# A change to a kernel

A Trainium2 kernel in raw Bass. Each change is traced through the code before it is run; then its result is given, and at the end why.

## The inputs

From the reference program:

~~~python
D_MODEL = 1024
BATCH = 1
SEQ = 1024
DEPTH = 2
GRID_W = 64
CTX_LEN = 256
N_EVEN = (DEPTH + 1) // 2
N_ODD = DEPTH // 2
NORM_EPS = 1e-6
CONV_WIDTH = D_MODEL // 2
CONV_TAPS = 3
RWKV_HEAD = 64
RWKV_HEADS = (D_MODEL // 2) // RWKV_HEAD
RWKV_WIDTH = RWKV_HEADS * RWKV_HEAD
DECAY_LORA = 64
ICLR_LORA = 64
RWKV_GN_EPS = 64e-5
A_COLS = 4 * CONV_WIDTH
RWKV_SHIFT_COLS = 3 * RWKV_WIDTH + DECAY_LORA + ICLR_LORA
RWKV_SPLITS = (RWKV_WIDTH, 2 * RWKV_WIDTH, 3 * RWKV_WIDTH, 3 * RWKV_WIDTH + DECAY_LORA)
EV_PROJ = A_COLS + RWKV_SHIFT_COLS + RWKV_WIDTH
EV_MIX = CONV_WIDTH + RWKV_WIDTH
MLA_HEADS = 8
QK_NOPE = 128
QK_ROPE = 64
V_HEAD = 128
Q_LORA = 384
KV_LORA = 256
MLA_WIDTH = MLA_HEADS * V_HEAD
Z_OFF = Q_LORA + KV_LORA + QK_ROPE
OD_PROJ = Z_OFF + MLA_WIDTH
SM_SCALE = (QK_NOPE + QK_ROPE) ** -0.5
ROPE_THETA = 10000.0
ROPE_PAIRS = QK_ROPE // 4
Q_BLOCK = 128
_first_inputs = first_inputs
_narrow_inputs = first_inputs
DEPTH_2 = 1
MIX_WIDTH = D_MODEL
def setup_inputs(seed=0):
    out = dict(first_inputs(seed))
    for name, value in second_inputs(seed + 1).items():
        if name != "x":
            out[name + "_2"] = value
    return out
def setup_inputs(seed=0):
    import zlib
    import numpy as np
    out = dict(_drawn_inputs(seed))
    spreads = {}
    factors = {}
    for name, (base, spread) in spreads.items():
        noise = np.random.default_rng([zlib.crc32(name.encode()), seed]).standard_normal(out[name].shape)
        drawn = base * np.exp(spread * noise) if base else spread * noise
        out[name] = jnp.asarray(drawn.astype(out[name].dtype))
    for name, factor in factors.items():
        out[name] = (out[name] * factor).astype(out[name].dtype)
    return out
~~~

## The kernel

This version passes the check below. Parts that the changes do not touch are left out, as marked.

~~~python
from contextlib import ExitStack
import concourse.bass as bass
from concourse import mybir
import numpy as np
F32 = mybir.dt.float32
F32R = mybir.dt.float32r
ALU = mybir.AluOpType
ACT = mybir.ActivationFunctionType
AX = mybir.AxisListType.X
P = 128
BANK = 512
D = 1024
# ... lines 13 to 19 left out
CH = 64
# ... lines 21 to 34 left out
    at, plan = 0, {}
# ... lines 36 to 56 left out
    ring.tiles = tiles
# ... lines 58 to 76 left out
    at, n = COL[name]
# ... lines 78 to 105 left out
def phase_start(g, x, ring, late):
    nc = g.nc
    NP, NW = FIRST_PAIRS, 5
# ... lines 109 to 112 left out
    done, rowed, turned, placed, biased = (g.sem(f"ada_{x}") for x in ("done", "rows_copied", "turned", "placed", "biased"))
    squares, sums, logs, rs_ready, normed = (g.sem(f"start_{x}") for x in ("squares", "sums", "logs", "rs", "normed"))
    scb, sc, prod = late.scb, late.sc, late.prod
    with ExitStack() as ctx:
# ... lines 117 to 121 left out
        acc = ctx.enter_context(nc.psum_tensor("ada_ps", [2, NP * P], F32))
        back = ctx.enter_context(nc.psum_tensor("ada_back", [P, BANK], F32))
        ps = ctx.enter_context(nc.psum_tensor("start_ps", [P, 3, BANK], F32))
        late_acc = ctx.enter_context(nc.psum_tensor("late_ps", [2, BANK], F32))
# ... lines 126 to 130 left out
        with nc.Block() as block:
# ... lines 132 to 231 left out
            def _(dve):
# ... lines 233 to 239 left out
                def norm(i):
                    o, n = GROUPS[i]
                    dve.wait_ge(rs_ready, i + 1)
                    for k in range(0, KD, 4):
                        xk = x[:, k:k + 4, o:o + n]
                        nc.vector.tensor_tensor(xk, xk, rs[:, o:o + n].unsqueeze(1).broadcast_to([P, 4, n]), ALU.mult).then_inc(normed, 1)
# ... lines 246 to 271 left out
def phase_even_inputs(g, h, x_rows, ring, late):
# ... lines 273 to 277 left out
    at = {(KIND[n], nth[n]): n for n in range(N)}
# ... lines 279 to 281 left out
    tables, done = (g.sem(f"ev_{x}") for x in ("tables", "done"))
    full, high, low = (g.sem(f"ev_{x}") for x in ("full_rows", "high_rows", "low_rows"))
    rowed, turned, placed, biased = (g.sem(f"late_{x}") for x in ("rows_copied", "turned", "placed", "biased"))
    ready, scaled, shift_in, both, mixed, tanh = (g.sem(f"ev_{x}") for x in ("ready", "scaled", "shift_in", "both", "mixed", "tanh"))
# ... lines 286 to 297 left out
    with ExitStack() as ctx:
        def sb(name, shape, dt=F32):
            return ctx.enter_context(nc.sbuf_tensor(f"ev_{name}", shape, dt))
# ... lines 301 to 307 left out
        ps = ctx.enter_context(nc.psum_tensor("ev_ps", [P, 2, NG, BANK], F32))
        aux = [ctx.enter_context(nc.psum_tensor(f"ev_aux{x}", [P, BANK], F32)) for x in range(2)]
# ... lines 310 to 312 left out
        with nc.Block() as block:
# ... lines 314 to 352 left out
            def _(pe):
# ... lines 354 to 384 left out
                def late_tiles(first, last):
                    for j in range(first, last):
# ... lines 387 to 670 left out
                    clamp(p, 2)
                    dve.wait_ge(rs, p + 1)
                    stt(out=kk[:], in0=mk[:], scalar=kk1024[:, p:p + 1], in1=L[:], op0=ALU.mult, op1=ALU.mult).then_inc(kk_done, 1)
                    decay(p, 0)
                    directed(p, 0)
                    shift("v", p)
                    decay(p, 1)
                    n = at["gc", p]
                    dve.wait_ge(u_out, NG * (p + 1))
                    for b, (o, m) in enumerate(GROUPS):
                        q = seg_of[b][1]
                        dve.wait_ge(done, NG * n + b + 1)
                        tt(pad[:, q:q + m], ps[:, n % 2, b, 0:m], res[:, o:o + m], ALU.mult).then_inc(cu, 1)
                    dve.wait_ge(cu, NG * (p + 1))
                    wc = [col(g, "conv_w", 4 * tap + p) for tap in range(3)]
                    ts(tmp[:], pad[:, 0:W_], wc[0], None, ALU.mult).then_inc(y, 1)
                    for tap in (1, 2):
                        dve.wait_ge(y, 3 * p + tap)
                        stt(out=tmp[:], in0=pad[:, tap:tap + W_], scalar=wc[tap], in1=tmp[:], op0=ALU.mult, op1=ALU.add).then_inc(y, 1)
                    directed(p, 1)
                    tt(t1[:], kd[:, 0], kd[:, 1], ALU.add).then_inc(ksum, 1)
                    dve.wait_ge(ksum, p + 1)
                    stt(out=t1[:], in0=t1[:], scalar=col(g, "r_k", p), in1=mr[:], op0=ALU.mult, op1=ALU.mult).then_inc(rksum, 1)
                    n = at["gb", p]
                    dve.wait_ge(y, 3 * p + 3)
                    for b, (o, m) in enumerate(GROUPS):
                        q = seg_of[b][1]
                        dve.wait_ge(done, NG * n + b + 1)
                        tt(res[:, o:o + m], ps[:, n % 2, b, 0:m], tmp[:, q - 1:q - 1 + m], ALU.mult).then_inc(byb, 1)
                    dve.wait_ge(z_out, NG * (p + 1))
                    dve.wait_ge(byb, NG * (p + 1))
                    tt(res[:], res[:], tmp[:, 0:T], ALU.mult).then_inc(gated, 1)
                    for c, (o, m) in enumerate(CH3):
                        dve.wait_ge(bon_mm, 3 * p + c + 1)
                        tt(t1[:, o:o + m], aux[c % 2][:, 0:m], mv[:, o:o + m], ALU.mult).then_inc(bon_out, 1)
        close_ring(g, ring)
        g.live += [*late.loaded, late.even, late.odd]
LEVELS = (2, 4, 8, 16)
@phase
def phase_scan(g):
    nc = g.nc
    NL = len(LEVELS)
    NB = T // P
# ... lines 714 to 721 stand in the diff
    yst = {(d, b): g.sem(f"sc_stored{d}{b}") for d in range(2) for b in range(2)}
    levels_ready = g.sem("sc_level_masks")
    consts, zeroed = g.sem("sc_consts"), g.sem("sc_zeroed")
    def done(eng, x, d, n, r=None):
        k = reps.get(x, 1)
        eng.wait_ge(S[x, d], n * k + (k if r is None else r + 1))
    def first_token(d, n):
        if d == 0:
            return P * n
        return P * (NBC - 1 - n) if n < NBC else CTX + P * (NB - 1 - n)
    HEADS = [(p, h) for h in range(2) for p in range(4)]
    ORDER = [(0, 1), (1, 0)]
    half = lambda x: slice(64 * x, 64 * x + 64)
    with ExitStack() as ctx:
        def sb(name, shape):
            return ctx.enter_context(nc.sbuf_tensor(f"sc_{name}", shape, F32))
        ar, bk, vt = sb("ar", [P, 3, 2, 4, 2, P]), sb("bk", [P, 2, 2, 4, 2, P]), sb("vt", [P, 2, 2, 4, P])
        mB, mK = sb("mB", [P, 2, 2, 8, 2, CH]), sb("mK", [P, 2, 2, 8, 2, CH])
# ... lines 740 to 745 stand in the diff
        lmh = sb("lm_halves", [P, 2, NL, CH])
        lm, hm, am, eye = sb("lm", [P, 2, NL, 32]), sb("hm", [P, CH]), sb("am", [P, 2]), sb("eye", [P, 32])
        bA, bB, bC, bD = ([ctx.enter_context(nc.psum_tensor(f"sc_b{x}{d}", [P, BANK], F32)) for d in range(2)] for x in "ABCD")
        with nc.Block() as block:
            @block.sync
            def _(sp):
                def load(n):
                    for d in range(2):
                        at = first_token(d, n)
                        if n >= 3:
                            done(sp, "YS", d, n - 3)
                        sp.dma_start(ar[:, n % 3, d].rearrange("c p k t -> c (p k) t"),
                                     g.arT[d].rearrange("c p k t -> c (p k) t")[:, :, at:at + P]).then_inc(ld[d, n % 2], 16)
                        if n >= 2:
                            done(sp, "trBK", d, n - 2)
                        sp.dma_start(bk[:, n % 2, d].rearrange("c p k t -> c (p k) t"),
                                     g.bkT[d].rearrange("c p k t -> c (p k) t")[:, :, at:at + P]).then_inc(ld[d, n % 2], 16)
                        sp.dma_start(vt[:, n % 2, d], g.vT[:, :, at:at + P]).then_inc(ld[d, n % 2], 16)
                def store(n):
                    for d in range(2):
                        at = first_token(d, n)
                        done(sp, "y", d, n)
                        sp.dma_start(g.yT[d][:, :, at:at + P], y[:, n % 2, d]).then_inc(yst[d, n % 2], 16)
                load(0)
                for dst, src in ((m1, "m1"), (mx, "mx"), (lm, "lm"), (hm, "hm"), (am, "am"), (eye, "eye32")):
                    sp.dma_start(dst[:], g.ins[src]).then_inc(consts, 16)
                load(1)
                for n in range(NB + 1):
                    if n >= 1:
                        store(n - 1)
                    if n + 2 < NB:
                        load(n + 2)
                for d in range(2):
                    for b in range(2):
                        sp.wait_ge(yst[d, b], 16 * (NB // 2))
            @block.tensor
            def _(pe):
                mm = nc.tensor.matmul
                def settle():
                    pe.nop(nofuse=True)
                def gram(n, x):
                    for d in range(2):
                        if x == 0:
                            pe.wait_ge(ld[d, n % 2], 48 * (n // 2 + 1))
                            if n:
                                done(pe, "Pev", d, n - 1)
                                done(pe, "zf", d, n - 1)
                        else:
                            done(pe, "mB", d, n)
                        settle()
                        for p in range(4):
                            for q in range(2):
                                for h in range(2):
                                    r, c = half(h), half(q)
                                    last = mm((bA, bB)[h][d][c, 128 * p:128 * p + 128], bk[r, n % 2, d, p, x, c], ar[r, n % 3, d, p, :, c],
                                              start=True, stop=True)
                        last.then_inc(S[("gB", "gK")[x], d], 2)
                def turn_v(n):
                    for d in range(2):
                        done(pe, "mK", d, n, 0)
                        for p in range(4):
                            last = nc.tensor.transpose(bA[d][:, 128 * p:128 * p + 128], vt[:, n % 2, d, p], g.ident[:])
                        last.then_inc(S["trV", d], 1)
                def turn_bk(n, x):
                    for d in range(2):
                        if x == 0:
                            done(pe, "mK", d, n, 1)
                        else:
                            done(pe, "Vev", d, n)
                        for p in range(4):
                            last = nc.tensor.transpose((bB, bA)[x][d][:, 128 * p:128 * p + 128], bk[:, n % 2, d, p, x], g.ident[:])
                        last.then_inc(S["trBK", d], 1)
                def mask_v(n):
                    for d in range(2):
                        done(pe, "Vev", d, n)
                        done(pe, "BKev", d, n, 0)
                        settle()
                        for j, (p, h) in enumerate(HEADS):
                            for q in range(2):
                                c = half(q)
                                last = mm(bB[d][c, 64 * j:64 * j + 64], mK[c, n % 2, d, j, 0],
                                          V[c, n % 2, d, 128 * p + 64 * h:128 * p + 64 * h + 64], start=True, stop=True)
                        last.then_inc(S["MV", d], 1)
                def level_p(n, l):
                    for d in range(2):
                        done(pe, "X", d, n, l)
                        if l == 0:
                            done(pe, "BKev", d, n, 1)
                            done(pe, "blocks", d, n)
# ... lines 835 to 853 stand in the diff
                        done(pe, "X", d, n, NL)
                        settle()
                        a, o = (0, 1) if d == 0 else (1, 0)
                        for j in range(8):
                            for q in range(2):
                                ra, ro = 64 * q + 32 * a, 64 * q + 32 * o
                                last = mm(bA[d][ro:ro + 32, 32 * j:32 * j + 32], mB[ra:ra + 32, n % 2, d, j, 0, 32 * o:32 * o + 32],
                                          X[ra:ra + 32, d, j], start=True, stop=True, tile_position=(ra, ro))
                        last.then_inc(S["lastP", d], 1)
                def last_z(n):
                    for d in range(2):
                        done(pe, "Pev", d, n)
                        settle()
                        a, o = (0, 1) if d == 0 else (1, 0)
                        for j in range(8):
                            for q in range(2):
                                ra, ro = 64 * q + 32 * a, 64 * q + 32 * o
                                last = mm(bB[d][ra:ra + 32, 32 * j:32 * j + 32], P5[ro:ro + 32, d, j], Z[ro:ro + 32, d, j],
                                          start=True, stop=True, tile_position=(ro, ra))
                        last.then_inc(S["lastZ", d], 1)
                def state_w(n, e):
                    if n or e:
                        m, f = (n, 0) if e else (n - 1, 1)
                        for d in range(2):
                            done(pe, "snew", d, m, f)
                            done(pe, "y1", d, m, f)
                            done(pe, "y", d, m, f)
                    else:
                        pe.wait_ge(zeroed, 1)
                    settle()
                    for p in range(4):
                        for h in range(2):
                            for d in range(2):
                                o, c = 256 * h + 64 * p, half(ORDER[d][e])
                                last = mm((bC, bD)[h][d][c, o:o + 64], ar[half(h), n % 3, d, p, 0, c], St[half(h), d, p], start=True, stop=True)
                                if p == 3 and h == 1:
                                    last.then_inc(S["W", d], 1)
                def state_u(n, e):
                    for d in range(2):
                        done(pe, "Wev", d, n, 2 * e + 1)
                        if e == 0:
                            done(pe, "zf", d, n)
                    settle()
                    for j in range(8):
                        for d in range(2):
                            o, c = slice(64 * j, 64 * j + 64), half(ORDER[d][e])
                            last = mm(bC[d][c, o], Zf[c, n % 2, d, j], W[c, d, o], start=True, stop=True)
                            if j == 7:
                                last.then_inc(S["U", d], 1)
                def state_ys(n, e):
                    b = n % 2
                    for d in range(2):
                        done(pe, "Uev", d, n, e)
                    settle()
                    for p in range(4):
                        for x in (2, 3, 0, 1):
                            for h in range(2):
                                for d in range(2):
                                    c, r, j = half(ORDER[d][e]), half(h), 4 * h + p
                                    o, ov = half(j), half(2 * p + h)
                                    at = 64 * p + (256 if x >= 2 else 0)
                                    lhs, rhs = ((U[c, d, o], mB[c, b, d, j, 1]), (V[c, b, d, ov], mK[c, b, d, j, 1]),
                                                (Bt[c, b, d, 0, ov], U[c, d, o]), (Bt[c, b, d, 1, ov], V[c, b, d, ov]))[x]
                                    mm(bD[d][r, at:at + 64], lhs, rhs, start=x % 2 == 0, stop=x % 2 == 1)
                    for p in range(4):
                        for h in range(2):
                            for d in range(2):
                                c, r = half(ORDER[d][e]), half(h)
                                last = mm(bC[d][r, 64 * p:64 * p + 64], St[r, d, p], ar[r, n % 3, d, p, 1, c], start=True, stop=True)
                                if p == 3 and h == 1:
                                    last.then_inc(S["YS", d], 1)
                pe.wait_ge(consts, 96)
                for n in range(NB + 1):
                    new, old = n < NB, n >= 1
                    if new:
                        gram(n, 0)
                    if old:
                        state_w(n - 1, 0)
                    if new:
                        gram(n, 1)
                    if old:
                        state_u(n - 1, 0)
                    if new:
                        turn_v(n)
                        turn_bk(n, 0)
                    if old:
                        state_ys(n - 1, 0)
                    if new:
                        turn_bk(n, 1)
                        mask_v(n)
                        level_p(n, 0)
                    if old:
                        state_w(n - 1, 1)
                    if new:
                        level_z(n, 0)
                        level_p(n, 1)
                    if old:
                        state_u(n - 1, 1)
                    if new:
                        level_z(n, 1)
                        level_p(n, 2)
                    if old:
                        state_ys(n - 1, 1)
                    if new:
                        level_z(n, 2)
                        level_p(n, 3)
                        level_z(n, 3)
                        last_p(n)
                        last_z(n)
            @block.gpsimd
            def _(pool):
                pool.wait_ge(consts, 96)
                for n in range(NB):
                    for d in range(2):
                        done(pool, "mB", d, n)
                        if n:
                            done(pool, "P", d, n - 1, NL - 1)
                        nc.gpsimd.tensor_tensor(mD[:, d], mB[:, n % 2, d, :, 0], hm[:].unsqueeze(1).broadcast_to([P, 8, CH]),
                                                ALU.mult).then_inc(S["blocks", d], 1)
            @block.vector
            def _(dve):
                tt, stt = nc.vector.tensor_tensor, nc.vector.scalar_tensor_tensor
                flat = lambda t: t.rearrange("s j c -> s (j c)")
                def masked(n, x, h):
                    for d in range(2):
                        done(dve, ("gB", "gK")[x], d, n, h)
                        tt((mB, mK)[x][:, n % 2, d, 4 * h:4 * h + 4].rearrange("s j k t -> s j (k t)"),
                           (bA, bB)[h][d][:].rearrange("s (j c) -> s j c", j=4),
                           m1[:, d].rearrange("s k t -> s (k t)").unsqueeze(1).broadcast_to([P, 4, 2 * CH]),
                           ALU.mult).then_inc(S[("mB", "mK")[x], d], 1)
                def base(n):
                    for d in range(2):
                        done(dve, "diag", d, n)
                        tt(Z[:, d], dg[:, d], mx[:, d, 1].unsqueeze(1).broadcast_to([P, 8, 32]), ALU.mult).then_inc(S["z0", d], 1)
                    for d in range(2):
                        done(dve, "z0", d, n)
                        tt(Z[:, d], Z[:, d], eye[:].unsqueeze(1).broadcast_to([P, 8, 32]), ALU.add).then_inc(S["Zbase", d], 1)
                    for d in range(2):
                        done(dve, "Zbase", d, n)
                        nc.vector.transpose(flat(X[:, d]), flat(Z[:, d])).then_inc(S["X", d], 1)
                def level_mask(n, l):
                    for d in range(2):
                        done(dve, "P", d, n, l)
                        tt(Pm[:, d].rearrange("s j (a c) -> s j a c", a=2),
                           bA[d][:, 0:256].rearrange("s (j c) -> s j c", j=8).unsqueeze(2).broadcast_to([P, 8, 2, 32]),
                           lmh[:, d, l].rearrange("s (a c) -> s a c", a=2).unsqueeze(1).broadcast_to([P, 8, 2, 32]),
                           ALU.mult).then_inc(S["Pm", d], 1)
                def level_add(n, l):
                    for d in range(2):
                        done(dve, "Z", d, n, l)
                        tt(flat(Z[:, d]), flat(Z[:, d]), bB[d][:, 0:256], ALU.add).then_inc(S["Zadd", d], 1)
                        done(dve, "Zadd", d, n, l)
                        nc.vector.transpose(flat(X[:, d]), flat(Z[:, d])).then_inc(S["X", d], 1)
                def inverse_diagonal(n):
                    for d in range(2):
                        tt(Zf[:, n % 2, d].rearrange("s j (a c) -> s j a c", a=2), Z[:, d].unsqueeze(2).broadcast_to([P, 8, 2, 32]),
                           hm[:].rearrange("s (a c) -> s a c", a=2).unsqueeze(1).broadcast_to([P, 8, 2, 32]), ALU.mult).then_inc(S["zdiag", d], 1)
                def inverse_corner(n):
                    for d in range(2):
                        o = 32 * (1 - d)
                        done(dve, "zdiag", d, n)
                        done(dve, "lastZ", d, n)
                        z = Zf[:, n % 2, d, :, o:o + 32]
                        stt(out=z, in0=bB[d][:, 0:256].rearrange("s (j c) -> s j c", j=8), scalar=am[:, d:d + 1], in1=z,
                            op0=ALU.mult, op1=ALU.add).then_inc(S["zf", d], 1)
                def state_w(n, e):
                    for d in range(2):
                        c = half(ORDER[d][e])
                        done(dve, "W", d, n, e)
                        if e == 0:
                            done(dve, "MVev", d, n)
                        for h in range(2):
                            o = slice(256 * h, 256 * h + 256)
                            tt(W[c, d, o], (bC, bD)[h][d][c, o], MV[c, n % 2, d, o], ALU.add).then_inc(S["Wev", d], 1)
                def state_s(n, e):
                    for d in range(2):
                        done(dve, "YS", d, n, e)
                        tt(tmp[:, d].rearrange("c p i -> c (p i)"), St[:, d].rearrange("c p i -> c (p i)"),
                           bD[d][:, 256:512], ALU.add).then_inc(S["stmp", d], 1)
                    for d in range(2):
                        pc = g.PC[:, d, first_token(d, n) // CH + ORDER[d][e]]
                        done(dve, "stmp", d, n, e)
                        tt(St[:, d], tmp[:, d], pc.unsqueeze(2).broadcast_to([P, 4, CH]), ALU.mult).then_inc(S["snew", d], 1)
                def output(n, e):
                    for d in range(2):
                        yq = y[:, n % 2, d, :, half(ORDER[d][e])]
                        done(dve, "y1", d, n, e)
                        tt(yq, bD[d][:, 0:256].rearrange("c (p t) -> c p t", p=4), yq, ALU.add).then_inc(S["y", d], 1)
                nc.vector.memset(St[:], 0.0).then_inc(zeroed, 1)
                dve.wait_ge(consts, 96)
                for d in range(2):
                    tt(lmh[:, d].rearrange("s l (a c) -> s l a c", a=2), lm[:, d].unsqueeze(2).broadcast_to([P, NL, 2, 32]),
                       hm[:].rearrange("s (a c) -> s a c", a=2).unsqueeze(1).broadcast_to([P, NL, 2, 32]), ALU.mult).then_inc(levels_ready, 1)
                dve.wait_ge(levels_ready, 2)
                for n in range(NB + 1):
                    new, old = n < NB, n >= 1
                    if new:
                        masked(n, 0, 0)
                        masked(n, 0, 1)
                    if old:
                        state_w(n - 1, 0)
                    if new:
# ... lines 1056 to 1058 left out
                    if old:
                        state_s(n - 1, 0)
                        output(n - 1, 0)
                    if new:
                        level_mask(n, 0)
                    if old:
                        state_w(n - 1, 1)
                    if new:
                        level_add(n, 0)
                        level_mask(n, 1)
                        level_add(n, 1)
                        level_mask(n, 2)
                    if old:
                        state_s(n - 1, 1)
                    if new:
                        level_add(n, 2)
                    if old:
                        output(n - 1, 1)
                    if new:
                        level_mask(n, 3)
                        level_add(n, 3)
                        inverse_diagonal(n)
                        inverse_corner(n)
            @block.scalar
            def _(act):
                cp = lambda o, i: nc.scalar.activation(o, i, ACT.Copy)
                def diagonal(n):
                    for d in range(2):
                        done(act, "mB", d, n)
                        if n:
                            done(act, "z0", d, n - 1)
                        for c in range(4):
                            k, a = slice(32 * c, 32 * c + 32), 32 * (c % 2)
                            cp(dg[k, d], mB[k, n % 2, d, :, 0, a:a + 32]).then_inc(S["diag", d], 1)
                def turned_v(n):
                    for d in range(2):
                        done(act, "trV", d, n)
                        cp(V[:, n % 2, d], bA[d][:]).then_inc(S["Vev", d], 1)
                def turned_bk(n, x):
                    for d in range(2):
                        done(act, "trBK", d, n, x)
                        cp(Bt[:, n % 2, d, x], (bB, bA)[x][d][:]).then_inc(S["BKev", d], 1)
                def masked_v(n):
# ... lines 1102 to 1107 stand in the diff
                        cp(P5[:, d].rearrange("s j c -> s (j c)"), bA[d][:, 0:256]).then_inc(S["Pev", d], 1)
                def state_u(n, e):
                    for d in range(2):
                        c = half(ORDER[d][e])
                        done(act, "U", d, n, e)
                        cp(U[c, d], bC[d][c]).then_inc(S["Uev", d], 1)
                def output(n, e):
                    for d in range(2):
                        done(act, "YS", d, n, e)
                        if e == 0 and n >= 2:
                            act.wait_ge(yst[d, n % 2], 16 * (n // 2))
                        cp(y[:, n % 2, d, :, half(ORDER[d][e])], bC[d][:, 0:256].rearrange("c (p t) -> c p t", p=4)).then_inc(S["y1", d], 1)
                for n in range(NB + 1):
                    new, old = n < NB, n >= 1
                    if new:
                        diagonal(n)
                    if old:
                        state_u(n - 1, 0)
                    if new:
                        turned_v(n)
                        turned_bk(n, 0)
                    if old:
                        output(n - 1, 0)
# ... lines 1131 to 1140 stand in the diff
    nc = g.nc
    hi, lo = mix
    loaded = [g.sem(f"eg_loaded{p}") for p in range(4)]
    extra = [g.sem(f"eg_extra{p}") for p in range(4)]
    conv_in = [g.sem(f"eg_conv_in{j}") for j in range(2)]
    ysum, mean, cen, sq, var, logs, rs = (g.sem(f"eg_{x}") for x in ("ysum", "mean", "centred", "squares", "var", "logs", "rs"))
    normed, plus, gated = (g.sem(f"eg_{x}") for x in ("normed", "plus", "gated"))
    conv_hi, conv_lo, y_hi, y_lo = (g.sem(f"eg_{x}") for x in ("conv_hi", "conv_lo", "y_hi", "y_lo"))
    with ExitStack() as ctx:
        tin = ctx.enter_context(nc.sbuf_tensor("eg_in", [P, 4, 4, T], F32))
        conv = ctx.enter_context(nc.sbuf_tensor("eg_conv", [P, 2, T], F32))
        sqb = ctx.enter_context(nc.sbuf_tensor("eg_sq", [P, 2, T], F32))
        ps = [ctx.enter_context(nc.psum_tensor(f"eg_ps{j}", [P, 3 * BANK], F32)) for j in range(2)]
        tok = [(o, min(BANK, T - o)) for o in range(0, T, BANK)]
        with nc.Block() as block:
            @block.sync
            def _(sp):
                for p in range(4):
                    sp.dma_start(tin[:, p, 0], g.yT[0, :, p]).then_inc(loaded[p], 16)
                    sp.dma_start(tin[:, p, 1], g.yT[1, :, p]).then_inc(loaded[p], 16)
            @block.gpsimd
            def _(pool):
                for p in range(4):
                    if p >= 2:
                        pool.wait_ge(conv_lo, p - 1)
                    pool.dma_start(conv[:, p % 2], g.mixT[p]).then_inc(conv_in[p % 2], 16)
                    pool.dma_start(tin[:, p, 2], g.bonT[p]).then_inc(extra[p], 16)
                    pool.dma_start(tin[:, p, 3], g.zbT[p]).then_inc(extra[p], 16)
                load_tile(pool, ring, 0)
                low_of_tile(nc, pool, ring, 0)
                load_tile(pool, ring, 1)
            @block.tensor
            def _(pe):
                def mean_of(p):
                    pe.wait_ge(ysum, p + 1)
                    if p:
                        pe.wait_ge(cen, p)
                    for o, w in tok:
                        mm = nc.tensor.matmul(ps[0][:, o:o + w], g.ones64[:], tin[:, p, 0, o:o + w], start=True, stop=True)
                    mm.then_inc(mean, 1)
                def variance_of(p):
                    pe.wait_ge(sq, p + 1)
                    if p:
# ... lines 1184 to 1267 left out
def phase_even_out(g, mix, xs, ssum, gate, scale, ring, a0):
# ... lines 1269 to 1272 left out
    done, added = (g.sem(f"eo_{x}") for x in ("done", "added"))
    xs_hi, xs_lo, squared, summed = (g.sem(f"eo_{x}") for x in ("xs_hi", "xs_lo", "squared", "summed"))
    with ExitStack() as ctx:
        def sb(name, shape, dt=F32):
            return ctx.enter_context(nc.sbuf_tensor(f"eo_{name}", shape, dt))
        x, sq = sb("x", [P, 2, T]), sb("sq", [P, T])
        ps = ctx.enter_context(nc.psum_tensor("eo_ps", [P, 2, NG, BANK], F32))
# ... lines 1280 to 1351 left out
def phase_odd_inputs(g, xs, rs, shift, ql, kl, kr, ring, a0):
# ... lines 1353 to 1364 left out
    done, scaled, biased = (g.sem(f"oi_{x}") for x in ("done", "scaled", "biased"))
    sh_hi, sh_lo, offsets, sums, logs, rs_ready = (g.sem(f"oi_{x}") for x in ("shift_hi", "shift_lo", "offsets", "sums", "logs", "rs"))
# ... lines 1367 to 1371 left out
    with ExitStack() as ctx:
        def sb(name, shape, dt=F32):
            return ctx.enter_context(nc.sbuf_tensor(f"oi_{name}", shape, dt))
# ... lines 1375 to 1377 left out
        ps = ctx.enter_context(nc.psum_tensor("oi_ps", [P, 2, 3, BANK], F32))
        aux = [ctx.enter_context(nc.psum_tensor(f"oi_aux{x}", [P, BANK], F32)) for x in range(2)]
# ... lines 1380 to 1551 left out
def phase_odd_heads(g, ql, kl, kr):
    nc = g.nc
    NP, NR, NO = 3, 4, 6
# ... lines 1555 to 1569 left out
    proj, raws, sqs, sums, logs, rss = (g.sem(f"oh_{x}") for x in ("proj", "raw", "squares", "sums", "logs", "rs"))
    normed, rots, cosd, sind, out_dve, out_act = (g.sem(f"oh_{x}") for x in ("normed", "rotated", "cos", "sin", "out_dve", "out_act"))
    stored = [g.sem(f"oh_stored{j}") for j in range(NO)]
    with ExitStack() as ctx:
        def sb(name, shape, dt=F32):
            return ctx.enter_context(nc.sbuf_tensor(f"oh_{name}", shape, dt))
        W = {x: [sb(f"{x}_hi", shape, F32R), sb(f"{x}_lo", shape, F32R), sb(f"{x}_raw", shape)]
# ... lines 1577 to 1581 left out
        pp = ctx.enter_context(nc.psum_tensor("oh_pp", [P, NP, BANK], F32))
        sp_ = ctx.enter_context(nc.psum_tensor("oh_sp", [P, 2, BANK], F32))
        rp = ctx.enter_context(nc.psum_tensor("oh_rp", [P, 2, BANK], F32))
# ... lines 1585 to 1591 left out
        with nc.Block() as block:
# ... lines 1593 to 1615 left out
            def _(pe):
                def project(u):
# ... lines 1618 to 1620 left out
                    if at >= NP:
                        last = [v for v in range(u) if projected(v)][at - NP]
                        if normal(last):
                            pe.wait_ge(sqs, upto(last + 1, normal))
                        else:
                            pe.wait_ge(out_act, last + 1 - upto(last + 1, normal))
# ... lines 1627 to 1752 left out
def phase_diff_attention(g, mix):
# ... lines 1754 to 1760 left out
    NE, NP, LAST = 3, 3, N + 6
# ... lines 1762 to 1768 left out
    sq_done, sums, logs, roots, normed, mix_hi, mix_lo, y_hi, y_lo = (
        g.sem(f"da_{x}") for x in ("squares", "sums", "logs", "roots", "normed", "mix_hi", "mix_lo", "y_hi", "y_lo"))
    hi, lo = mix
    with ExitStack() as ctx:
        def sb(name, shape, dt=F32):
            return ctx.enter_context(nc.sbuf_tensor(f"da_{name}", shape, dt))
# ... lines 1775 to 1779 left out
        big = ctx.enter_context(nc.psum_tensor("da_big", [P, 2, 2 * BANK], F32))
        small = ctx.enter_context(nc.psum_tensor("da_small", [P, 2, BANK], F32))
        tr = ctx.enter_context(nc.psum_tensor("da_tr", [P, BANK], F32))
        po = ctx.enter_context(nc.psum_tensor("da_o", [P, BANK], F32))
# ... lines 1784 to 1993 left out
def phase_second_out(g, mix, h, ops, ssum, raw, ring, a0):
# ... lines 1995 to 1998 left out
    done, added = (g.sem(f"so_{x}") for x in ("done", "added"))
# ... lines 2000 to 2003 left out
    with ExitStack() as ctx:
        def sb(name, shape, dt=F32):
            return ctx.enter_context(nc.sbuf_tensor(f"so_{name}", shape, dt))
        x, sq = sb("x", [P, 2, LAT]), sb("sq", [P, LAT])
        ps = ctx.enter_context(nc.psum_tensor("so_ps", [P, 2, NG, BANK], F32))
# ... lines 2009 to 2105 left out
def phase_odd_out(g, mix, xs, ssum, ring, a0):
# ... lines 2107 to 2110 left out
    done, added = (g.sem(f"oo_{x}") for x in ("done", "added"))
    xs_hi, xs_lo, squared, summed = (g.sem(f"oo_{x}") for x in ("xs_hi", "xs_lo", "squared", "summed"))
    gate = g.mod[:, 2 * (24 + 16):2 * (24 + 24)].rearrange("p (k s) -> p k s", s=2)[:, :, 0]
    with ExitStack() as ctx:
        def sb(name, shape, dt=F32):
            return ctx.enter_context(nc.sbuf_tensor(f"oo_{name}", shape, dt))
        x, sq = sb("x", [P, 2, LAT]), sb("sq", [P, LAT])
        ps = ctx.enter_context(nc.psum_tensor("oo_ps", [P, 2, NG, BANK], F32))
# ... lines 2119 to 2187 left out
def phase_mixer_inputs(g, xs, rs, ring, a0):
# ... lines 2189 to 2198 left out
    NP, NR, NO = 3, 3, 4
# ... lines 2200 to 2203 left out
    S = {x: g.sem(f"mi_{x}") for x in (
        "v_hi", "v_lo", "tables", "gates_w", "padded", "row_sums", "row_logs", "col_sums", "col_logs", "rs", "rs_col",
        "proj", "evac", "squares", "sums", "logs", "roots", "summand", "rotated", "tables_w", "cos", "sin", "out_dve", "out_act", "weights",
        "e", "u1", "um1", "den", "recden", "lnu", "kahan", "eq", "sp", "w8", "tiny_ready",
        "conv", "ga", "gx", "sig_a", "sig_x", "tanh", "a", "igx", "a2", "m2", "lnm", "mult", "u", "h", "gelu", "gated", "ysq", "ysum",
        "ysums", "ylogs", "yrs", "ynorm")}
# ... lines 2210 to 2218 left out
    with ExitStack() as ctx:
        def sb(name, shape, dt=F32):
            return ctx.enter_context(nc.sbuf_tensor(f"mi_{name}", shape, dt))
# ... lines 2222 to 2229 left out
        pp = ctx.enter_context(nc.psum_tensor("mi_pp", [P, NP, BANK], F32))
        sp_ = ctx.enter_context(nc.psum_tensor("mi_sp", [P, 2, BANK], F32))
        gp = ctx.enter_context(nc.psum_tensor("mi_gp", [P, 2, BANK], F32))
        rp = ctx.enter_context(nc.psum_tensor("mi_rp", [P, BANK], F32))
# ... lines 2234 to 2309 left out
                    nc.tensor.matmul(sp_[:, h % 2], g.ones64[:], sq[:, h % 2], start=True, stop=True).then_inc(S["sums"], 1)
# ... lines 2311 to 2594 left out
def phase_latent_attention(g, mix, ring):
# ... lines 2596 to 2608 left out
    both = (slice(0, 64), slice(64, 128))
    with ExitStack() as ctx:
        def sb(x, shape, dt=F32):
            return ctx.enter_context(nc.sbuf_tensor(f"ma_{x}", shape, dt))
# ... lines 2613 to 2619 left out
        ps = ctx.enter_context(nc.psum_tensor("ma_s", [P, 3 * BANK], F32))
        tr = ctx.enter_context(nc.psum_tensor("ma_tr", [P, 3 * BANK], F32))
        po = ctx.enter_context(nc.psum_tensor("ma_o", [P, 2, BANK], F32))
# ... lines 2623 to 2765 left out
def phase_ffn(g, h, ops, raw, rs, operands):
# ... lines 2767 to 2772 left out
    BANKS = ["Y", "Z", "Y", "X", "Y", "Z", "Y"]
# ... lines 2774 to 2781 left out
    sums, logs, rs_ready, done = (g.sem(f"ff_{x}") for x in ("sums", "logs", "rs", "done"))
# ... lines 2783 to 2788 left out
    steps, last, evac, stored, last_stored = (g.sem(f"ff_{x}") for x in ("steps", "last", "evacuated", "stored", "last_stored"))
    with ExitStack() as ctx:
        def sb(name, shape, dt=F32, side="right"):
            return ctx.enter_context(nc.sbuf_tensor(f"ff_{name}", shape, dt, side=side))
        w_hi, w_lo = sb("w_hi", [P, PROD, HK, P], F32R), sb("w_lo", [P, PROD, HK, P], F32R)
        e = sb("w_sums", [P, HK, BANK])
        ps = ctx.enter_context(nc.psum_tensor("ff_ps", [P, 8, BANK], F32))
# ... lines 2796 to 2803 left out
        bank_of = [{"Y": 0, "Z": 1, "X": 2}, {"Y": 5, "Z": 6, "X": 7}]
        bank = lambda u, name: ps[:, bank_of[u % 2][name]]
# ... lines 2806 to 2852 left out
        with nc.Block() as block:
            @block.sync
            def _(sp):
                for u in range(2, NU):
                    sp.wait_ge(w_lo_done, PROD * (u - 1))
                    for half in range(2):
                        s = 2 * (u % 2) + half
                        sp.dma_start(raw[:, s], g.ins["w_up"][u + NU * half]).then_inc(loaded[s], 16)
                def load_mid(q, j):
# ... lines 2862 to 2867 left out
                    else:
                        t = 2 * j + (NK if q in ("b21", "b22") else 0)
                        half = first if q in ("b11", "b21") else second
                        for p_ in range(2):
                            sp.wait_ge(mid_stored[p_], 16 * (t // 2 + 1))
                        sp.dma_start(pairs[q][j].rearrange("p (a c) -> p a c", a=2), g.mid[t:t + 2, :, half].rearrange("a p c -> p a c")).then_inc(b_in[q][j], 16)
                def down_weights(half, ks, j):
                    part, pair_ = divmod(ks * NP_ + j, FFN_PART // 2)
                    return g.ins["w_down"][part, HK * half:HK * half + HK, :, 2 * pair_:2 * pair_ + 2].rearrange("m p k c -> p m (k c)")
# ... lines 2877 to 2925 left out
            def _(pe):
# ... lines 2927 to 2950 left out
                def down(s):
# ... lines 2952 to 2961 left out
                    for m in range(HK):
                        mm = product(nc, group(i)[:, m], (w_hi[:, w_slot(s), m], w_lo[:, w_slot(s), m]),
                                     (wslot(w_hi, t_slot(s)), wslot(w_lo, t_slot(s))), DFRESH[i] and k == 0, k == NK - 1, not DFRESH[i])
                        if s == NS - 1:
                            mm.then_inc(last, 1)
# ... lines 2967 to 2978 left out
            def _(act):
# ... lines 2980 to 3058 left out
                keep(p5, 0, P5, "Z", c22, p5_kept)
# ... lines 3060 to 3065 left out
                for u in range(1, NU):
# ... lines 3067 to 3074 left out
                    keep(p5, u, P5, "Z", c22, p5_kept)
# ... lines 3076 to 3092 left out
            def _(dve):
                tt, stt = nc.vector.tensor_tensor, nc.vector.scalar_tensor_tensor
                def add(u, j):
                    s = 2 * (u % 2)
                    if u >= 2:
                        for half in range(2):
                            dve.wait_ge(loaded[s + half], 16 * (u // 2))
# ... lines 3100 to 3112 left out
                def corner(u, name, j, kept, mine, x_, half):
# ... lines 3114 to 3119 left out
                    tt(rows[x_][:, half], bank(u, name), {"X": p1, "Y": p5, "Z": u2}[name], ALU.add).then_inc(mine, 1)
# ... lines 3121 to 3202 left out
                for u in range(NU):
# ... lines 3204 to 3224 left out
                    corner(u, "X", P2, p1_kept, c11, 0, first)
# ... lines 3226 to 3238 left out
                    corner(u, "Z", P3, u2_kept, c12, 0, second)
# ... lines 3240 to 3261 left out
                for m in range(HK):
                    dve.wait_ge(last, m + 1)
# ... lines 3264 to 3274 left out
        def sb(name, shape):
            return ctx.enter_context(nc.sbuf_tensor(name, shape, F32))
# ... lines 3277 to 3352 left out
def lay_out(v):
# ... lines 3354 to 3383 left out
    half = np.arange(P) // 64
# ... lines 3385 to 3387 left out
    return {
        "cols": np.ascontiguousarray(table),
        "ident": ident, "ones": np.ones((P, P), f), "ones64": (half[:, None] == half[None, :]).astype(f),
# ... lines 3391 to 3393 left out
        "c_rows": np.ascontiguousarray(np.broadcast_to(np.stack([v["c"].reshape(-1), v["c_ctx"].reshape(-1)]), (P, 2, D))),
# ... lines 3395 to 3412 left out
        "restart": np.broadcast_to((np.arange(T) % CH != 0).astype(f), (P, T)).copy(),
# ... lines 3414 to 3434 left out
    both = lambda m: np.kron(np.eye(2, dtype=f), m)
    return {"perm_axial": both(perm), "cs_axial": np.concatenate([cs, cs]), "perm_rot": both(perm2),
            "cs_rot": np.concatenate([cs2, cs2])}
def scan_masks():
# ... lines 3439 to 3448 left out
        same = r // (2 * b) == c // (2 * b)
        lm[:, 0, i], lm[:, 1, i] = same & (r // b > c // b), same & (r // b < c // b)
    half = (np.arange(P) // 32) % 2
    return {"m1": m1, "mx": mx, "lm": lm, "hm": (half[:, None] == t // 32).astype(f),
            "am": np.stack([half == 0, half == 1], axis=1).astype(f), "eye32": (r == c).astype(f)}
# ... lines 3454 to 3464 left out
~~~

## The check

Each version is built for the chip and then run in the instruction-level simulator with its race detector on. The run must end, and the outputs must be finite and agree with the reference within bounds. A version can fail by a data race, a semaphore race, a deadlock, NaN or inf, wrong values, a read of memory that it has not written, or a refusal by the build. The simulator fills memory that was never written with NaN and refuses most reads of bytes that still belong to an earlier tile. The race detector takes semaphore waits and drains, with what follows from them, as order. Queue order serves between TensorE's matmuls and transposes, except in the row-tile case below; on another engine it does not order a compute instruction's write after an earlier compute instruction's read, whatever the distance. It also counts as data races, when nothing orders them, two engines on one PSUM bank and 32-partition quadrant, reads included; two matmuls from different row tiles of one tiling mode into one bank and quadrant; and two Pool instructions in which different Q7 cores both read or both write the same 16 partitions, the cores being counted from each operand's start partition. A wait on an engine's compute instruction covers its earlier compute instructions. Most reads of SBUF or PSUM bytes last written under another tensor's name are refused, padding included.

## Change 1, to the kernel above

~~~diff
--- before.py
+++ after.py
@@ -714,8 +714,8 @@
     NBC = CTX // P
     names = ["gB", "gK", "trV", "trBK", "MV", "P", "Z", "lastP", "lastZ", "W", "U", "YS",
              "mB", "mK", "z0", "Zbase", "X", "Pm", "Zadd", "zdiag", "zf", "Wev", "stmp", "snew", "y",
-             "diag", "blocks", "Uev", "Vev", "BKev", "MVev", "Pev", "y1"]
-    reps = {"gB": 2, "gK": 2, "mB": 2, "mK": 2, "trBK": 2, "BKev": 2, "P": NL, "Z": NL, "Pm": NL, "Zadd": NL, "X": NL + 1, "diag": 4,
+             "diag", "blocks", "Uev", "Vev", "BKev", "MVev", "Pev", "y1", "Zs"]
+    reps = {"Zs": 2 * NL, "gB": 2, "gK": 2, "mB": 2, "mK": 2, "trBK": 2, "BKev": 2, "P": NL, "Z": NL, "Pm": NL, "Zadd": NL, "X": NL + 1, "diag": 4,
             "W": 2, "U": 2, "YS": 2, "Wev": 4, "Uev": 2, "stmp": 2, "snew": 2, "y1": 2, "y": 2}
     S = {(x, d): g.sem(f"sc_{x}{d}") for x in names for d in range(2)}
     ld = {(d, b): g.sem(f"sc_loaded{d}{b}") for d in range(2) for b in range(2)}
@@ -740,6 +740,7 @@
         V, Bt, MV, Zf = sb("V", [P, 2, 2, BANK]), sb("Bt", [P, 2, 2, 2, BANK]), sb("MV", [P, 2, 2, BANK]), sb("Zf", [P, 2, 2, 8, CH])
         dg, Z, X, P5 = (sb(x, [P, 2, 8, 32]) for x in ("diag", "Z", "X", "P5"))
         mD, Pm = sb("mD", [P, 2, 8, CH]), sb("Pm", [P, 2, 8, CH])
+        Zs = sb("Z_swapped", [P, 2, 4, 32])
         W, U = sb("W", [P, 2, BANK]), sb("U", [P, 2, BANK])
         St, tmp, y = sb("S", [P, 2, 4, CH]), sb("Stmp", [P, 2, 4, CH]), sb("y", [P, 2, 2, 4, P])
         m1, mx = sb("m1", [P, 2, 2, CH]), sb("mx", [P, 2, 2, 32])
@@ -835,19 +836,21 @@
                         settle()
                         for j in range(8):
                             for q in range(2):
-                                c = half(q)
-                                last = mm(bA[d][c, 32 * j:32 * j + 32], mD[c, d, j], X[c, d, j], start=True, stop=True)
+                                c, o = half(q), half(1 - q if j % 2 else q)
+                                last = mm(bA[d][o, 32 * j:32 * j + 32], mD[c, d, j], X[c, d, j], start=True, stop=True)
                         last.then_inc(S["P", d], 1)
                 def level_z(n, l):
                     for d in range(2):
                         done(pe, "Pm", d, n, l)
+                        done(pe, "Zs", d, n, 2 * l + 1)
                         if l == 0:
                             done(pe, "MVev", d, n)
                         settle()
                         for j in range(8):
                             for q in range(2):
-                                c = half(q)
-                                last = mm(bB[d][c, 32 * j:32 * j + 32], Pm[c, d, j], Z[c, d, j], start=True, stop=True)
+                                o, c = half(q), half(1 - q if j % 2 else q)
+                                last = mm(bB[d][o, 32 * j:32 * j + 32], Pm[c, d, j], Zs[c, d, j // 2] if j % 2 else Z[c, d, j],
+                                          start=True, stop=True)
                         last.then_inc(S["Z", d], 1)
                 def last_p(n):
                     for d in range(2):
@@ -1102,6 +1105,14 @@
                     for d in range(2):
                         done(act, "MV", d, n)
                         cp(MV[:, n % 2, d], bB[d][:]).then_inc(S["MVev", d], 1)
+                def swapped(n, l):
+                    for d in range(2):
+                        if l == 0:
+                            done(act, "Zbase", d, n)
+                        else:
+                            done(act, "Zadd", d, n, l - 1)
+                        for q in range(2):
+                            cp(Zs[half(1 - q), d], Z[half(q), d, 1::2]).then_inc(S["Zs", d], 1)
                 def corner(n):
                     for d in range(2):
                         done(act, "lastP", d, n)
@@ -1131,10 +1142,16 @@
                     if new:
                         turned_bk(n, 1)
                         masked_v(n)
+                        swapped(n, 0)
+                        swapped(n, 1)
                     if old:
                         state_u(n - 1, 1)
+                    if new:
+                        swapped(n, 2)
+                    if old:
                         output(n - 1, 1)
                     if new:
+                        swapped(n, 3)
                         corner(n)
 @phase
 def phase_even_gate(g, mix, ring):
~~~

### Trace

1. The hunks, in order.
- Hunk 1: new semaphores `S["Zs", d]`, with `reps["Zs"] = 2 * NL = 8`.
- Hunk 2: new SBUF tensor `Zs`, [P, 2, 4, 32] fp32, 1 KiB per partition.
- Hunk 3a, `level_p`: for odd j the output goes to the other half of `bA[d]`, `o = half(1 - q)`; the operands stay on `half(q)`.
- Hunk 3b, `level_z`: a new wait on `Zs`. For odd j the operands come from `half(1 - q)` (`Pm`, `Zs[c, d, j // 2]`); the output stays on `half(q)` of `bB[d]`.
- Hunk 4: new ScalarE `swapped(n, l)`, waiting on `Zbase` or `Zadd`, copying `Z[half(q), d, 1::2]` to `Zs[half(1 - q), d]`.
- Hunk 5: four calls of `swapped` in the ScalarE loop.

2. Counts. `swapped` increments `Zs` twice per (n, l, d), 8 per n, equal to `reps`. `done(pe, "Zs", d, n, 2 * l + 1)` waits for 8n + 2l + 2: 2 at (0, 0), 8 at (0, 3), 10 at (1, 0), 38 at n = 4, l = 2. Each value is the second copy of `swapped(n, l)`. One engine increments in order, so no other increment meets the wait. ScalarE's new waits are `Zbase >= n + 1` and `Zadd >= 4n + l`, each a value VectorE produces once.

3. Values. For odd j, rows `half(q)` give a product landing on `half(1 - q)` of `bA`. `level_mask` multiplies by `lmh[:, d, l]`, built from `lm` and `hm`. `hm` depends on `(arange(P) // 32) % 2`, period 64. The definition of `r` behind `lm` is left out; the `"eye32": (r == c)` line uses the same `r`. If `lm` has period 64, the mask is unchanged under the swap. `level_z` reads `Pm[half(1 - q), d, j]`, the product of chunk q, with `Zs[half(1 - q), d, j // 2]`, which holds `Z[half(q), d, j]`: index 1::2 gives j = 1, 3, 5, 7 at slots 0 to 3. The output returns to `half(q)`. The data paths agree.

4. SBUF hazards on `Z` and `Zs`.
- Does `level_add(n, l)` overwrite `Z` while `swapped(n, l)` reads it? It waits `done(dve, "Z", d, n, l)`; `level_z(n, l)` waited for both copies first. Closed.
- Does `swapped(n, l)` overwrite `Zs` while `level_z(n, l - 1)` reads it? It waits `Zadd(n, l - 1)`, which follows `Z(n, l - 1)`. For l = 0, `Zbase(n)` is issued on VectorE after `level_add(n - 1, 3)`, whose wait on `Z` covers the last reader.
- `base(n + 1)` writes `Z` after `level_add(n, 3)`, hence after `swapped(n, 3)` by the same chain.
- Every byte of `Zs[:, d]` is written by the two copies before the first read at value 2.
- The copy from partitions 0–63 to 64–127 is of a kind the Trainium skill does not say is refused; both sides are SBUF fp32 starting at 0 or 64.

5. Deadlock? ScalarE order: `masked_v(n)`, `swapped(n, 0)`, `swapped(n, 1)`, `state_u(n - 1, 1)`, `swapped(n, 2)`, `output(n - 1, 1)`, `swapped(n, 3)`, `corner(n)`.
- `swapped(n, 1)` needs `level_add(n, 0)`, which needs PE `level_z(n, 0)`. Ahead of that PE has `state_w(n - 1, 1)`, needing `y1` e = 0 from `output(n - 1, 0)`, issued earlier on ScalarE. VectorE's `state_w(n - 1, 1)` needs only that PE step. It resolves.
- `state_u(n - 1, 1)` needs PE `state_u(n - 1, 1)`, after `level_p(n, 1)`, which needs `X` from `level_add(n, 0)`. Available.
- `swapped(n, 2)` needs `level_add(n, 1)`, from `level_z(n, 1)`, which needs `swapped(n, 1)`, already issued.
- `output(n - 1, 1)` needs `state_ys(n - 1, 1)`, needing `Uev` e = 1, issued earlier.
- `swapped(n, 3)` needs `level_add(n, 2)`; ahead of it `state_s(n - 1, 1)` needs `YS` only. VectorE's `output(n - 1, 1)` needs `y1`, issued before `swapped(n, 3)`.
No cycle forms. The call site of `base(n)` is left out.

6. PSUM writes in `level_p`. Each matmul has K = 64, M = 64, N = 32. The Trainium skill, "TensorE: Matmul & The Clock Gate", ties the row tile to the operands' start partition and the column tile to the output's start partition. At n = 0, l = 0, d = 0, all into the one bank `bA[0]`:

| j, q | row tile | output partitions | columns |
|---|---|---|---|
| 0, 0 | 0 | 0–63 | 0:32 |
| 0, 1 | 64 | 64–127 | 0:32 |
| 1, 0 | 0 | 64–127 | 32:64 |
| 1, 1 | 64 | 0–63 | 32:64 |
| 2, 0 | 0 | 0–63 | 64:96 |

Before the change each half of the bank in this function was written by one row tile only. Now (0, 1) from row tile 64 and (1, 0) from row tile 0 are neighbours on the queue and both write quadrants 2 and 3 of `bA[0]`. Likewise (1, 1) and (2, 0) share quadrants 0 and 1. Does anything order them? The waits and `settle()` stand before the j loop, and the only increment is `last.then_inc(S["P", d], 1)` after it. No wait or drain lies between. Disjoint columns do not help: the Trainium skill, "PSUM — Partial Sum Buffer", states that different row tiles cannot access one bank at the same time and that software must synchronise them, and reports a collision for two writes from different row tiles of one tiling mode into one bank and quadrant. The check exempts exactly this case from queue order. By contrast `gram` sends its two row tiles h to different banks, `(bA, bB)[h]`, and `last_p` keeps each row tile on its own quadrant.

7. A count against that finding. The unchanged `state_ys` writes `bD[d][r, ...]` from rows `c = half(ORDER[d][e])`, fixed per d within a call, so one row tile per bank; `state_w` splits h over `bC` and `bD`. In `state_u`, rows and output are both `c`. None of these mixes row tiles in a quadrant without a wait, so no passing line contradicts step 6.

8. `level_z` has the same pattern in `bB[d]`: (j = 0, q = 1) runs rows 64 into partitions 64–127, then (j = 1, q = 0) runs rows 64 into 0–63, which (0, 0) wrote from rows 0; (1, 1) runs rows 0 into 64–127. Again two row tiles per quadrant with no wait. All matmuls have `start=True, stop=True`, so written-bits raise no separate fault.

9. Weighing. Counts, SBUF ordering, queue order and values close on the printed lines, with the period of `lm` unseen. The row-tile conflict of step 6 is in the instruction stream on every schedule and is first met in `level_p(0, 0)` on `bA[0]`, then in `level_z(0, 0)`. A refusal of off-diagonal tiles by the build is unlikely, since `gram` already uses rows `r` with outputs `c` in all four combinations. The forecast is a data race reported as a PSUM bank conflict across row tiles.

Verdict before the run: it fails with a data race (chance of passing: 7 in 100).

### Result

The version failed with a data race.

~~~text
PsumBankConflict: PSUM bank conflict (core 0): PE WRITE(sc_bA0) and the earlier PE WRITE(sc_bA0) both use PSUM bank 0, partitions 64-95, and nothing orders them: the earlier instruction is PE instruction #2810 and engine PE is only synchronized with PE instructions through #2772. PSUM collision: two Tensor Engine matmuls from different row tiles (stationary operands at SBUF partitions 64 and 0, tiling mode 64x64) write the same PSUM bank quadrant (partitions 64-127 and 64-127) without ordering. The PE array runs different row tiles of one tiling mode concurrently; on trn2 this is NRT error 1004 (PSUM_COLLISION) at 4 or more fp32 columns per matmul and silently wrong sums at 1-2 columns.
Prior Instruction I-4796 :  PE Matmult out=[dt.float32@sc_bA0_set+32768:[[512, 64], [1, 32]]] in=[dt.float32@sc_X_set+32768:[[512, 64], [1, 32]], dt.float32@sc_mD_set+65536:[[1024, 64], [1, 64]]] start_tensor_calc=True stop_tensor_calc=True tile_size=(64, 64) tile_position=(64, 64) 
Current Instruction I-4797 :  PE Matmult out=[dt.float32@sc_bA0_set+32800:[[512, 64], [1, 32]]] in=[dt.float32@sc_X_set+32:[[512, 64], [1, 32]], dt.float32@sc_mD_set+64:[[1024, 64], [1, 64]]] start_tensor_calc=True stop_tensor_calc=True tile_size=(64, 64) tile_position=(0, 64) 
~~~

## Why change 1 failed

Another version passed the same check. Against the failing version (the hunks that bear on the fault; 4 others are left out):

~~~diff
--- before.py
+++ after.py
@@ -746,7 +746,11 @@
         m1, mx = sb("m1", [P, 2, 2, CH]), sb("mx", [P, 2, 2, 32])
         lmh = sb("lm_halves", [P, 2, NL, CH])
         lm, hm, am, eye = sb("lm", [P, 2, NL, 32]), sb("hm", [P, CH]), sb("am", [P, 2]), sb("eye", [P, 32])
-        bA, bB, bC, bD = ([ctx.enter_context(nc.psum_tensor(f"sc_b{x}{d}", [P, BANK], F32)) for d in range(2)] for x in "ABCD")
+        bAB = [ctx.enter_context(nc.psum_tensor(f"sc_bAB{d}", [P, 2 * BANK], F32)) for d in range(2)]
+        bA, bB = ([b[:, BANK * x:BANK * x + BANK] for b in bAB] for x in range(2))
+        bC, bD = ([ctx.enter_context(nc.psum_tensor(f"sc_b{x}{d}", [P, BANK], F32)) for d in range(2)] for x in "CD")
+        CROSSED = [(j, q, crossed) for jj in range(4) for q in range(2) for j, crossed in ((jj, False), (jj + 4, True))]
+        level_out = lambda d: bAB[d][:].rearrange("s (j c) -> s j c", j=8)[:, :, 0:32]
         with nc.Block() as block:
             @block.sync
             def _(sp):
@@ -832,25 +836,22 @@
                         done(pe, "X", d, n, l)
                         if l == 0:
                             done(pe, "BKev", d, n, 1)
+                            done(pe, "MVev", d, n)
                             done(pe, "blocks", d, n)
                         settle()
-                        for j in range(8):
-                            for q in range(2):
-                                c, o = half(q), half(1 - q if j % 2 else q)
-                                last = mm(bA[d][o, 32 * j:32 * j + 32], mD[c, d, j], X[c, d, j], start=True, stop=True)
+                        for j, q, crossed in CROSSED:
+                            c, o = half(q), half(1 - q if crossed else q)
+                            last = mm(bAB[d][o, 128 * j:128 * j + 32], mD[c, d, j], X[c, d, j], start=True, stop=True)
                         last.then_inc(S["P", d], 1)
                 def level_z(n, l):
                     for d in range(2):
                         done(pe, "Pm", d, n, l)
                         done(pe, "Zs", d, n, 2 * l + 1)
-                        if l == 0:
-                            done(pe, "MVev", d, n)
                         settle()
-                        for j in range(8):
-                            for q in range(2):
-                                o, c = half(q), half(1 - q if j % 2 else q)
-                                last = mm(bB[d][o, 32 * j:32 * j + 32], Pm[c, d, j], Zs[c, d, j // 2] if j % 2 else Z[c, d, j],
-                                          start=True, stop=True)
+                        for j, q, crossed in CROSSED:
+                            o, c = half(q), half(1 - q if crossed else q)
+                            last = mm(bAB[d][o, 128 * j:128 * j + 32], Pm[c, d, j], Zs[c, d, j - 4] if crossed else Z[c, d, j],
+                                      start=True, stop=True)
                         last.then_inc(S["Z", d], 1)
                 def last_p(n):
                     for d in range(2):
~~~

The crossing in `level_p`, `c, o = half(q), half(1 - q if j % 2 else q)`, sends both row tiles into the same quadrants of one bank. I-4796 is j = 0, q = 1, `tile_position=(64, 64)`. I-4797 is j = 1, q = 0, `tile_position=(0, 64)`, 32 columns further (32768 to 32800). Both write partitions 64–127 of `sc_bA0`, and the waits and `settle()` stand before the loop. The check's rule, repeated by the message: queue order does not serve across row tiles of one tiling mode in one bank and quadrant. In the passing kernel `c = half(q)` gave rows and output alike, so one call used one row tile per quadrant.

The repair joins `bA` and `bB` into `bAB`, [P, 2 * BANK], and writes at `128 * j`. Uncrossed j = 0..3 start at columns 0 to 384, the first bank; crossed j = 4..7 start at 512 to 896, the second. Each bank and quadrant sees one row tile per call, in `level_z` too. In both functions the second bank takes partitions 64–127 from row tile 0 and partitions 0–63 from row tile 64. The `MVev` wait moves to `level_p`, which now writes `bB`. This removes the conflict itself.

The Trainium skill, "PSUM — Partial Sum Buffer", reports error 1004 for such writes from 4 fp32 columns; these have 32, so a chip would be harmed (not run).

The trace in hindsight. The forecast was right. Step 6 decided it, naming the very pair: (0, 1) from row tile 64 and (1, 0) from row tile 0, quadrants 2 and 3 of `bA[0]`. Step 8's second fault, in `level_z`, was not reached; the passing version does not have it. Step 3 rested on the left-out definition of `r` and step 5 on the left-out call of `base(n)`. The passing version still crosses outputs and reads `Zs[c, d, j - 4]`, but four of its hunks are not printed, so its copy into `Zs` and its mask cannot be read here and the doubts of steps 3 and 4 are not settled by the printed lines. The message shows the build accepted off-diagonal tiles, as step 9 expected.

To carry over. When a change moves a tiled matmul's output to partitions other than its operands' rows, list row tile against bank and quadrant for every matmul between two waits that cover the earlier ones; a quadrant of one bank written from two row tiles of one tiling mode needs a separate bank or quadrant, a single row tile, or, between the two matmuls, a semaphore wait that covers the earlier one or an explicit drain, and disjoint columns do not help.
